# A change to a kernel

A Trainium2 kernel in Tile. Each change is traced through the code before it is run; then its result is given, and at the end why.

## The inputs

From the reference program:

~~~python
D_MODEL = 1024
BATCH = 1
SEQ = 512
DEPTH = 2
N_MIXERS = 2
N_GLA_LAYERS = (DEPTH + 1) // 2
N_SWA_LAYERS = DEPTH // 2
GLA_HEADS = 4
GLA_DK = D_MODEL // 2
GLA_DV = D_MODEL
GLA_HK = GLA_DK // GLA_HEADS
GLA_HV = GLA_DV // GLA_HEADS
GLA_GATE_RANK = 16
GLA_GATE_NORMALIZER = 16.0
GLA_CHUNK = 64
GLA_IN = 2 * GLA_DK + 2 * GLA_DV + GLA_GATE_RANK
SWA_HEAD_DIM = 64
SWA_Q_HEADS = D_MODEL // SWA_HEAD_DIM
SWA_GROUP = 8
SWA_KV_HEADS = SWA_Q_HEADS // SWA_GROUP
SWA_WINDOW = 128
SWA_BLOCK = SWA_WINDOW
SWA_IN = (SWA_Q_HEADS + 2 * SWA_KV_HEADS) * SWA_HEAD_DIM
D_FF = 4 * D_MODEL
NORM_EPS = 1e-6
POOL_WINDOWS = (2, 4, 8, 16)
POOL_GROUP = D_MODEL // 8
POOL_WIDTH = POOL_GROUP * len(POOL_WINDOWS)
SSM_D_INNER = D_MODEL
SSM_HEAD_DIM = 64
SSM_HEADS = SSM_D_INNER // SSM_HEAD_DIM
SSM_GROUPS = 2
SSM_STATE = 128
SSM_CONV = 4
SSM_CHUNK = 128
SSM_CONV_DIM = SSM_D_INNER + 2 * SSM_GROUPS * SSM_STATE
EVEN_IN = POOL_WIDTH + SSM_D_INNER + SSM_CONV_DIM + SSM_HEADS
def setup_inputs(seed=0):
    out = dict(first_inputs(seed))
    for name, value in second_inputs(seed + 1).items():
        if name != "x":
            out[name + "_2"] = value
    return out
def setup_inputs(seed=0):
    import zlib
    import numpy as np
    out = dict(_drawn_inputs(seed))
    spreads = {}
    factors = {'gla_b_gate_up': 8.0,
     'swa_sinks': 7.274,
     'pool_scale_2': 3.714,
     'conv_b_2': 8.0,
     'd_skip_2': 8.0,
     'ssm_norm_w_2': 4.522,
     'q_norm_w_2': 8.0,
     'kv_norm_w_2': 5.023,
     'fgate_b_2': 29.944}
    for name, (base, spread) in spreads.items():
        noise = np.random.default_rng([zlib.crc32(name.encode()), seed]).standard_normal(out[name].shape)
        drawn = base * np.exp(spread * noise) if base else spread * noise
        out[name] = __import__('jax').numpy.asarray(drawn.astype(out[name].dtype))
    for name, factor in factors.items():
        out[name] = (out[name] * factor).astype(out[name].dtype)
    return out
~~~

## The kernel

This version passes the check below. Parts that the changes do not touch are left out, as marked.

~~~python
import numpy as np
import concourse.bass as bass
import concourse.tile as tile
from concourse import mybir
F32 = mybir.dt.float32
BF16 = mybir.dt.bfloat16
F32R = mybir.dt.float32r
U32 = mybir.dt.uint32
AF = mybir.ActivationFunctionType
ALU = mybir.AluOpType
P, T, D, NT = 128, 512, 1024, 4
NEG = -1.0e30
ALPHA = 4.0 ** 0.25
GLA_IN, SWA_IN, EVEN_IN, ODD_IN, DFF, DFF2 = 3088, 1280, 3088, 2344, 4096, 2816
def _consts():
# ... lines 16 to 25 left out
    add = lambda keep: np.where(keep, 0.0, NEG).astype(np.float32)
# ... lines 27 to 140 left out
class Net:
    def __init__(self, tc, I, out, weights, stack):
        self.tc, self.nc, self.I, self.out, self.W = tc, tc.nc, I, out, weights
        pool = lambda name, bufs, **k: stack.enter_context(tc.tile_pool(name=name, bufs=bufs, **k))
        self.pw = pool("w", 1)
        self.ps = pool("ps", 4, space=bass.MemoryType.PSUM)
# ... lines 147 to 156 left out
        self.ident = self.c("ident")
# ... lines 158 to 171 left out
    def bank(self, tag):
        return self.ps.tile([P, 512], F32, tag=tag, name=self.nm("ps" + tag), bufs=4)
    def big(self, dt=F32R):
        return self.pw.tile([P, 8, T], dt, tag="T", name=self.nm("T"), bufs=6)
    def s(self, dt=F32):
        return self.pw.tile([P, 512], dt, tag="s", name=self.nm("s"), bufs=8)
    def w(self, dt=F32):
        return self.pw.tile([P, 512], dt, tag="w", name=self.nm("w"), bufs=12)
    def sm(self, n=16, bufs=12):
        return self.pw.tile([P, 16], F32, tag="sm", name=self.nm("sm"), bufs=bufs)[:, :n]
    def junk(self):
        return self.pw.tile([P, 512], BF16, tag="junk", name=self.nm("junk"), bufs=1)
    def small(self):
        b = self.pw.tile([P, 56], F32, tag="small", name=self.nm("small"), bufs=1)
# ... lines 186 to 188 left out
    def bcast(self, name):
        b = self.pw.tile([P, D], F32, tag="wb", name=self.nm("wb"), bufs=2)
        r = BROWS.index(name)
        self.nc.gpsimd.dma_start(b, self.I["bvec"][r : r + 1, :].to_broadcast([P, D]))
        return b
    def split(self, hi, lo, src, scale=None, bias=None):
        nc = self.nc
        if bias is not None:
            nc.scalar.activation(hi, src, AF.Identity, bias=bias)
            nc.vector.scalar_tensor_tensor(out=lo, in0=src, scalar=bias, in1=hi.bitcast(F32), op0=ALU.add, op1=ALU.subtract)
# ... lines 199 to 201 left out
        else:
            nc.scalar.copy(hi, src)
            nc.vector.tensor_tensor(out=lo, in0=src, in1=hi.bitcast(F32), op=ALU.subtract)
    def mm(self, out, a, b, first, last):
        self.nc.tensor.matmul(out, a, b, start=first, stop=last)
    def mm3(self, out, ah, al, bh, bl, first, last):
        self.mm(out, ah, bh, first, False)
        self.mm(out, ah, bl, False, False)
        self.mm(out, al, bh, False, last)
    def unit(self, stream, parts, l, rows, ku, scale=None):
        nc = self.nc
        off, w = self.W.block(stream, parts, l, rows, ku)
        n = ku * w
        raw = self.pw.tile([P, 1024], F32, tag="raw", name=self.nm("raw"), bufs=2)[:, :n]
        hi = self.pw.tile([P, 1024], F32R, tag="whi", name=self.nm("whi"), bufs=4)[:, :n]
        lo = self.pw.tile([P, 1024], F32R, tag="wlo", name=self.nm("wlo"), bufs=4)[:, :n]
        nc.sync.dma_start(raw, self.I["w_" + stream][off : off + P * n].rearrange("(p c) -> p c", p=P))
        if scale is None:
            self.split(hi, lo, raw)
        else:
            for k in range(ku):
                c = slice(k * w, (k + 1) * w)
                self.split(hi[:, c], lo[:, c], raw[:, c], scale=scale(rows[k * P] // P))
        return hi, lo, w
    def units(self, stream, parts, l, korder, scale=None, rowmap=None):
# ... lines 227 to 230 left out
        for i in range(0, len(korder), ku):
            ks = korder[i : i + ku]
            rows = np.concatenate([np.arange(k * P, (k + 1) * P) for k in ks])
            if rowmap is not None:
                rows = rowmap[rows]
            yield (ks,) + self.unit(stream, parts, l, rows, len(ks), scale)
    def gemm_a(self, stream, l, tiles, xT, evac, scale=None, halves=False, K=8, tag="g"):
# ... lines 238 to 242 left out
        if halves:
            us = list(us)
            xT.trace(2)
            for th in range(2):
                tok = slice(256 * th, 256 * th + 256)
                for i in range(0, N, 2):
                    b = self.bank("ga"[(i // 2) % 2])
                    for j in range(i, min(i + 2, N)):
                        r = b[: ws[j], 256 * (j - i) : 256 * (j - i) + 256]
                        for ks, wh, wl, w in us:
                            for q, k in enumerate(ks):
                                cc = slice(q * w + o[j], q * w + o[j + 1])
                                self.mm3(r, wh[:, cc], wl[:, cc], hi[:, k, tok], lo[:, k, tok], k == 0, k == K - 1)
# ... lines 256 to 259 left out
        bs = [self.bank(tag) for _ in tiles]
        for ks, wh, wl, w in us:
            def one(j, q, k):
                cc = slice(q * w + o[j], q * w + o[j + 1])
# ... lines 264 to 273 left out
    def gemm_b(self, stream, l, parts, xT, evac, scale=None, tokens=False, K=8, tag="g"):
# ... lines 275 to 277 left out
        def one(b, t, q, k, wh, wl, w):
            tok = slice(t * P, t * P + P)
            cc = slice(q * w, q * w + w)
            self.mm(b[:, :w], hi[:, k, tok], wh[:, cc], k == 0, False)
            self.mm(b[:, :w], hi[:, k, tok], wl[:, cc], False, False)
            self.mm(b[:, :w], lo[:, k, tok], wh[:, cc], False, k == K - 1)
        if tokens:
            us = list(us)
            xT.trace(2)
            for t in range(NT):
                b = self.bank("g")
# ... lines 289 to 294 left out
        bs = [self.bank(tag) for _ in range(NT)]
# ... lines 296 to 305 left out
    def out_gemm(self, stream, src, l, K, act, bound, scale=None, rowmap=None, order1=None):
        banks = {}
        for half in range(2):
# ... lines 309 to 311 left out
            bs = [self.bank("ga"[half]) for _ in range(NT)]
# ... lines 313 to 315 left out
            def one(t, k, q, wh, wl, w):
                ah, al = act(k, t)
                cc = slice(q * w, q * w + w)
                self.mm(bs[t], ah, wh[:, cc], k == order[0], False)
                self.mm(bs[t], ah, wl[:, cc], False, False)
                self.mm(bs[t], al, wh[:, cc], False, k == order[-1])
# ... lines 322 to 333 left out
    def units_late(self, stream, parts, l, korder, scale=None, rowmap=None):
        w = sum(len(c) for _, c in parts)
        ku = 1024 // w
        for i in range(0, len(korder), ku):
            ks = korder[i : i + ku]
            rows = np.concatenate([np.arange(k * P, (k + 1) * P) for k in ks])
            mapped = rows if rowmap is None else rowmap[rows]
# ... lines 341 to 347 left out
    def rstd(self, ss, n, eps, cols=1):
        r = self.sm(cols)
        self.nc.gpsimd.tensor_scalar(out=r, in0=ss, scalar1=1.0 / n, scalar2=eps, op0=ALU.mult, op1=ALU.add)
        r2 = self.sm(cols)
        self.nc.gpsimd.tensor_tensor(out=r2, in0=r, in1=self.half[:, :cols], op=ALU.pow)
        return r2
    def sumsq2(self, a, b):
        nc = self.nc
        ss = self.sm(2)
        for i, src in enumerate((a, b)):
            nc.scalar.activation(self.junk(), src, AF.Square, accum_out=ss[:, i : i + 1])
        s1 = self.sm(1)
        nc.gpsimd.tensor_tensor(out=s1, in0=ss[:, 0:1], in1=ss[:, 1:2], op=ALU.add)
        return self.rstd(s1, D, 1e-6)
    def to_xT(self, t, halves, xT):
        nc = self.nc
        hi, lo = xT
        tok = slice(t * P, t * P + P)
        for h in range(2):
            b = self.bank("ga"[h])
            for i in range(4):
                nc.tensor.transpose(b[:, i * P : i * P + P], halves[h][:, i * P : i * P + P], self.ident)
            ks = slice(4 * h, 4 * h + 4)
            self.split(hi[:, ks, tok], lo[:, ks, tok], b.rearrange("p (k c) -> p k c", k=4))
    def pre(self, t, xT, norm):
# ... lines 373 to 375 left out
        if norm:
            r = self.sumsq2(*hs)
            ys = []
            for h in range(2):
                y = self.w()
                nc.vector.tensor_scalar(out=y, in0=hs[h], scalar1=r, scalar2=None, op0=ALU.mult)
                ys.append(y)
            hs = ys
        xT.pend.append(lambda: self.to_xT(t, hs, xT))
    def post_rms(self, t, pa, pb, wb, bo=None):
        nc = self.nc
        hs = [pa, pb]
        if bo is not None:
            for h in range(2):
                f = self.w()
                nc.vector.tensor_tensor(out=f, in0=hs[h], in1=bo[:, 512 * h : 512 * h + 512], op=ALU.add)
                hs[h] = f
        r = self.sumsq2(*hs)
        for h in range(2):
            c = slice(512 * h, 512 * h + 512)
            m = self.w()
            nc.vector.scalar_tensor_tensor(out=m, in0=hs[h], scalar=r, in1=wb[:, c], op0=ALU.mult, op1=ALU.mult)
            nc.vector.tensor_tensor(out=self.x[t][:, c], in0=self.x[t][:, c], in1=m, op=ALU.add)
    def post_ln(self, t, pa, pb, g, b):
        nc = self.nc
        x = self.x[t]
        st = self.sm(12)
        for h, p in enumerate((pa, pb)):
            c = slice(512 * h, 512 * h + 512)
            nc.vector.scalar_tensor_tensor(out=x[:, c], in0=x[:, c], scalar=ALPHA, in1=p, op0=ALU.mult, op1=ALU.add)
            nc.vector.bn_stats(st[:, 6 * h : 6 * h + 6], x[:, c])
        mv = self.sm(2)
        nc.vector.bn_aggr(mv, st.rearrange("p (a b) -> p a b", a=2))
        r = self.rstd(mv[:, 1:2], 1.0, 1e-5)
        nc.vector.scalar_tensor_tensor(out=x, in0=x, scalar=mv[:, 0:1], in1=g, op0=ALU.subtract, op1=ALU.mult)
        nc.vector.scalar_tensor_tensor(out=x, in0=x, scalar=r, in1=b, op0=ALU.mult, op1=ALU.add)
# ... lines 412 to 429 left out
    def start(self, norm):
        xT = self.new_xT()
        for t in range(NT):
            (self.nc.scalar if t % 2 else self.nc.sync).dma_start(self.x[t], self.I["x"][t * P : t * P + P, :])
# ... lines 434 to 436 left out
    def ffn(self, xT, kind, l, post, nxt):
# ... lines 438 to 443 left out
        col = lambda n: np.arange(n * P, n * P + P)
        for g in range(8 if mlp else 11):
            if mlp:
                tiles = [("mlp_w_up", col(4 * g + j)) for j in range(4)]
# ... lines 448 to 451 left out
            else:
                tiles = [(s, col(2 * g + j)) for s in ("ffn_w_gate_2", "ffn_w_up_2") for j in range(2)]
# ... lines 454 to 462 left out
        bs = {(hf, t): self.bank("ga"[hf]) for hf in range(2) for t in range(NT)}
        def one(hf, t, k, ah, al, wh, wl):
            tok = slice(t * P, t * P + P)
            self.mm(bs[hf, t], ah[:, tok], wh, k == 0, False)
            self.mm(bs[hf, t], ah[:, tok], wl, False, False)
            self.mm(bs[hf, t], al[:, tok], wh, False, k == K - 1)
# ... lines 469 to 471 left out
        for i in range(K // 2):
            hl = []
            for k in (2 * i, 2 * i + 1):
                hh, ll = self.w(F32R), self.w(F32R)
                self.split(hh, ll, h(k))
                hl.append((hh, ll))
            rows = np.arange(2 * i * P, 2 * i * P + 2 * P)
            for hf in range(2):
                wh, wl, w = self.unit(stream, [(src, np.arange(512) + 512 * hf)], l, rows, 2)
                for q in range(2):
                    a = (2 * i + q, hl[q][0], hl[q][1], wh[:, q * w : q * w + w], wl[:, q * w : q * w + w])
                    if i >= K // 2 - 2:
                        late.append((hf, a))
# ... lines 485 to 492 left out
    def gla(self, xT, post, nxt):
# ... lines 494 to 498 left out
        nc.gpsimd.dma_start(wraw, self.I["wg3"])
        w3 = self.w(F32R)
        nc.scalar.copy(w3, wraw)
# ... lines 502 to 510 left out
        def ev_glr(j, b, t0, t1):
            nc.scalar.copy(g3[0:16], b)
            nc.scalar.copy(g3[64:80], b)
            nc.vector.tensor_tensor(out=g3[32:48], in0=b, in1=g3[0:16].bitcast(F32), op=ALU.subtract)
        def gates():
            la = []
            for t in range(NT):
                z = self.bank("a")
                self.mm(z, g3[:, t * P : t * P + P], w3, True, True)
                a = self.w()
                nc.scalar.activation(a, z, AF.Abs)
                nc.scalar.activation(a, a, AF.Exp, scale=-1.0)
                nc.scalar.activation(a, a, AF.Ln, bias=one)
                nc.vector.scalar_tensor_tensor(out=a, in0=z, scalar=0.0, in1=a, op0=ALU.min, op1=ALU.subtract)
                la.append(a)
            for h in range(4):
                b = self.bank("a")
                for t in range(NT):
                    self.mm(b[:, t * P : t * P + P], la[t][:, h * P : h * P + P], self.c("tri64"), True, True)
                E[h], Ei[h] = self.s(), self.s()
                nc.scalar.activation(E[h], b, AF.Exp)
                nc.scalar.activation(Ei[h], b, AF.Exp, scale=-1.0)
                dec[h] = self.sm(8)
                nc.gpsimd.tensor_copy(dec[h], E[h].rearrange("p (n c) -> p n c", c=64)[:, :, 63])
        def ev_qk(names):
            def ev(j, b, t0, t1):
                kind, h = names[j]
                if kind == "q":
                    nc.vector.scalar_tensor_tensor(out=E[h], in0=b, scalar=float(128 ** -0.5), in1=E[h], op0=ALU.mult, op1=ALU.mult)
# ... lines 540 to 545 left out
        def v_half(i, tokens=False):
            def ev(t, b):
                nc.scalar.copy(vv[:, t, 512 * i : 512 * i + 512], b)
# ... lines 549 to 553 left out
        def head(h):
            qd, ki = E[h], Ei[h]
            hc = slice(256 * h, 256 * h + 256)
            ke = self.w()
            r64 = lambda a: a.rearrange("p (n c) -> p n c", c=64)
            nc.gpsimd.tensor_tensor(out=r64(ke), in0=r64(ki), in1=dec[h].unsqueeze(2).to_broadcast([P, 8, 64]), op=ALU.mult)
            qz = []
            for c in range(2):
# ... lines 562 to 564 left out
                nc.gpsimd.tensor_copy(v4(z), v4(qd))
                qz.append(z)
            b = self.bank("a")
            for t in range(NT):
                nc.tensor.transpose(b[:, t * P : t * P + P], ke[:, t * P : t * P + P], self.ident)
            keT = self.w()
            nc.scalar.copy(keT, b)
            S = [self.w() for _ in range(4)]
            Sn = lambda n: S[(n - 1) // 2][:, ((n - 1) % 2) * 256 : ((n - 1) % 2) * 256 + 256]
            for n in range(7):
                if n % 2 == 0:
                    b = self.bank("a")
                r = b[:, (n % 2) * 256 : (n % 2) * 256 + 256]
                rows = slice(64 * (n % 2), 64 * (n % 2) + 64)
                self.mm(r, keT[rows, (n // 2) * P : (n // 2) * P + P], vv[rows, n // 2, hc], True, True)
                if n == 0:
                    nc.scalar.copy(Sn(1), r)
                else:
                    nc.vector.scalar_tensor_tensor(out=Sn(n + 1), in0=Sn(n), scalar=dec[h][:, n : n + 1], in1=r, op0=ALU.mult, op1=ALU.add)
            b = self.bank("a")
            for t in range(NT):
                self.mm(b[:, t * P : t * P + P], ki[:, t * P : t * P + P], qd[:, t * P : t * P + P], True, True)
            at = self.w()
            nc.gpsimd.memset(at, 0.0)
            r4 = lambda a: a.rearrange("p (t c) -> p t c", t=NT)
            nc.vector.copy_predicated(r4(at), self.c("tri64").bitcast(U32).unsqueeze(1).to_broadcast([P, NT, P]), r4(b))
            ss = self.sm(4)
            obs = []
            for t in range(NT):
                if t % 2 == 0:
                    ob = self.bank("a")
                    obs.append(ob)
                r = ob[:, (t % 2) * 256 : (t % 2) * 256 + 256]
                tok = slice(t * P, t * P + P)
                self.mm(r, at[:, tok], vv[:, t, hc], True, False)
                if t > 0:
                    self.mm(r, qz[0][:, tok], Sn(2 * t), False, False)
                self.mm(r, qz[1][:, tok], Sn(2 * t + 1), False, True)
                nc.scalar.activation(self.junk()[:, :256], r, AF.Square, accum_out=ss[:, t : t + 1])
            r_ = self.rstd(ss, 256, 1e-6, 4)
            on = []
            for t in range(NT):
                if t % 2 == 0:
                    on.append(self.w())
                c = slice((t % 2) * 256, (t % 2) * 256 + 256)
                nc.vector.scalar_tensor_tensor(out=on[-1][:, c], in0=obs[t // 2][:, c], scalar=r_[:, t : t + 1], in1=gg[:, t, hc], op0=ALU.mult, op1=ALU.mult)
            for j in range(2):
                b = self.bank("a")
                for t in range(NT):
                    c0 = (t % 2) * 256 + j * P
                    nc.tensor.transpose(b[:, t * P : t * P + P], on[t // 2][:, c0 : c0 + P], self.ident)
# ... lines 616 to 632 left out
    def swa(self, xT, post, nxt):
# ... lines 634 to 636 left out
        small = self.small()
        nsink = self.sm()
        nc.vector.tensor_scalar(out=nsink, in0=small[:, 0:16], scalar1=-1.0, scalar2=None, op0=ALU.mult)
# ... lines 640 to 642 left out
        def ev(names):
            def f(j, b, t0, t1):
                n = names[j]
                if n == "k":
                    self.split(kh[:, t0:t1], kl[:, t0:t1], b, bias=self.v("swab", 8))
                elif n == "v":
                    vT = self.w()[:, : t1 - t0]
                    nc.scalar.activation(vT, b, AF.Identity, bias=self.v("swab", 9))
                    p = self.bank("a")[:, : t1 - t0]
                    for c in range(0, t1 - t0, P):
                        nc.tensor.transpose(p[:, c : c + P], vT[:, c : c + P], self.ident)
                    self.split(vh[:, t0:t1], vl[:, t0:t1], p)
                else:
                    self.split(qh[:, n, t0:t1], ql[:, n, t0:t1], b, bias=self.v("swab", n))
            return f
# ... lines 658 to 664 stand in the diff
                p = self.s()
                ps.append(p)
                k0 = max(b - 1, 0) * P
                nk = b * P + P - k0
                for hh in range(2):
                    rows = slice(64 * hh, 64 * hh + 64)
                    r = bk[:, 256 * hh : 256 * hh + nk]
                    pr = p[:, 256 * hh : 256 * hh + nk]
                    qs = slice(b * P, b * P + P)
                    self.mm3(r, qh[rows, j, qs], ql[rows, j, qs], kh[rows, k0 : k0 + nk], kl[rows, k0 : k0 + nk], True, True)
# ... lines 675 to 677 left out
                    nc.vector.tensor_tensor_reduce(out=v(pr), in0=v(r), in1=m, scale=-0.125, scalar=nsink[:, 2 * j + hh : 2 * j + hh + 1],
                                                   op0=ALU.add, op1=ALU.min, accum_out=nm[:, i : i + 1])
                    nc.scalar.activation(pr, pr, AF.Exp, scale=-1.0, bias=nm[:, i : i + 1], accum_out=den[:, i : i + 1])
            es = self.sm(8)
            nc.vector.tensor_tensor(out=es.rearrange("p (b h) -> p b h", h=2), in0=nm.rearrange("p (b h) -> p b h", h=2),
                                    in1=small[:, 2 * j : 2 * j + 2].unsqueeze(1).to_broadcast([P, 4, 2]), op=ALU.add)
            nc.scalar.activation(es, es, AF.Exp)
            nc.vector.tensor_tensor(out=den, in0=den, in1=es, op=ALU.add)
            nc.vector.reciprocal(den, den)
            for b in range(4):
                for hh in range(2):
# ... lines 689 to 694 stand in the diff
                bk = self.bank("a")
                for hh in range(2):
                    c0 = 256 * hh
                    nc.tensor.transpose(bk[:, c0 : c0 + P], ps[kt][:, c0 + (P if kt else 0) : c0 + (P if kt else 0) + P], self.ident)
                    if kt < 3:
                        nc.tensor.transpose(bk[:, c0 + P : c0 + 256], ps[kt + 1][:, c0 : c0 + P], self.ident)
                pth, ptl = self.w(F32R), self.w(F32R)
                v = lambda a: a.rearrange("p (a c) -> p a c", a=2)[:, :, :nq]
                self.split(v(pth), v(ptl), v(bk))
                ks = slice(kt * P, kt * P + P)
                for hh in range(2):
                    r = o[hh][:, kt * P : kt * P + nq]
                    c = slice(256 * hh, 256 * hh + nq)
                    self.mm(r, vh[:, ks], pth[:, c], kt == 0, False)
                    self.mm(r, vh[:, ks], ptl[:, c], False, False)
                    self.mm(r, vl[:, ks], pth[:, c], False, kt == 3)
            for hh in range(2):
# ... lines 712 to 725 stand in the diff
        return xT2
    def even(self, xT, post, nxt):
        nc = self.nc
        src = "even_w_in_2"
        ar = np.arange
        small = self.small()
        tm = lambda a: a.rearrange("p a c -> p (a c)").rearrange("p (t c) -> p t c", t=NT)
        h8 = lambda a: a.rearrange("p (e c) -> p e c", c=64)
        b8 = lambda a: a.unsqueeze(2).to_broadcast([P, 8, 64])
        z, xs, ub = tm(self.big(F32)), None, None
        cst = self.w(F32R)
        identr, evmr, selr = cst[:, 0:128], cst[:, 128:256], cst[:64, 256:272]
        nc.gpsimd.memset(cst.bitcast(F32), 0.0)
        nc.scalar.copy(identr, self.ident)
        nc.scalar.copy(evmr, self.c("evm"))
        nc.scalar.copy(selr, self.c("sel")[:64])
        st = self.w(F32R)
# ... lines 743 to 750 stand in the diff
                nc.scalar.activation(z[:, t, 512 * i : 512 * i + 512], b, AF.Silu)
            self.gemm_b("ev_in", 0, [(src, 512 + 512 * i + ar(512))], xT, ev, tokens=tokens)
        def ev_dt(b):
            d = self.w()
            nc.scalar.activation(d[:16], b, AF.Identity, bias=self.v("dtb", 0)[:16])
            p = self.bank("a")
            for t in range(NT):
                nc.tensor.transpose(p[:, 16 * t : 16 * t + 16], d[:16, t * P : t * P + P], self.ident[:16, :16])
# ... lines 759 to 761 left out
            nc.scalar.activation(u, u, AF.Exp, scale=-1.0)
            V.tensor_scalar(out=s, in0=u, scalar1=2.0, scalar2=None, op0=ALU.add)
# ... lines 764 to 767 left out
            for n in (15, 13, 11, 9, 7, 5, 3):
                V.scalar_tensor_tensor(out=da, in0=da, scalar=1.0 / n, in1=u, op0=ALU.add, op1=ALU.mult)
            V.scalar_tensor_tensor(out=da, in0=da, scalar=1.0, in1=s, op0=ALU.add, op1=ALU.mult)
            V.tensor_scalar(out=u, in0=p[:, :64], scalar1=0.0, scalar2=0.5, op0=ALU.max, op1=ALU.mult)
            V.tensor_tensor(out=dt, in0=da, in1=u, op=ALU.add)
            V.tensor_scalar(out=dt, in0=dt, scalar1=2.0, scalar2=None, op0=ALU.mult)
            al = self.sm()
            nc.scalar.activation(al, small[:, 40:56], AF.Exp)
            r4 = lambda a: a.rearrange("p (t h) -> p t h", t=NT)
            V.scalar_tensor_tensor(out=r4(da), in0=r4(dt), scalar=-1.0, in1=al.unsqueeze(1).to_broadcast([P, NT, 16]), op0=ALU.mult, op1=ALU.mult)
            p = self.bank("a")
            acs, tot = p[:, 0:64], p[:, 64:128]
            self.mm(acs, self.c("tri"), da, True, True)
            self.mm(tot, self.c("ones").to_broadcast([P, P]), da, True, True)
            nc.scalar.activation(eacs, acs, AF.Exp)
            nc.scalar.activation(cd, tot, AF.Exp)
            V.tensor_scalar(out=nacs, in0=acs, scalar1=-1.0, scalar2=None, op0=ALU.mult)
            V.tensor_tensor(out=dst, in0=tot, in1=nacs, op=ALU.add)
            nc.scalar.activation(dst, dst, AF.Exp)
            p = self.bank("a")
            for t in range(NT):
                self.mm(p[:16, t * P : t * P + P], da[:, 16 * t : 16 * t + 16], self.c("tri"), True, True)
            nc.scalar.copy(st[0:16], p[:16])
            nc.vector.tensor_tensor(out=st[32:48], in0=p[:16], in1=st[0:16].bitcast(F32), op=ALU.subtract)
        def conv(n, b, out):
            nc.scalar.activation(out, b, AF.Identity, scale=self.v("convw", 36 + n), bias=self.v("convb", n))
            for i in (1, 2, 3):
                nc.vector.scalar_tensor_tensor(out=out[:, i:], in0=b[:, : T - i], scalar=self.v("convw", 12 * (3 - i) + n), in1=out[:, i:], op0=ALU.mult, op1=ALU.add)
            nc.scalar.activation(out, out, AF.Silu)
        def ev(names):
            def f(j, b, t0, t1):
                nonlocal xs, ub
# ... lines 800 to 802 left out
                elif n[0] == "B":
# ... lines 804 to 806 left out
                    p = self.bank("a")
                    for t in range(NT):
                        nc.tensor.transpose(p[:, t * P : t * P + P], Bm[g][:, t * P : t * P + P], self.ident)
                    Bt[g] = self.s()
                    nc.scalar.copy(Bt[g], p)
                elif n[0] == "C":
                    g = int(n[1])
                    Cm[g] = self.s()
                    conv(10 + g, b, Cm[g])
                    p = self.bank("a")
                    for t in range(NT):
                        c = slice(t * P, t * P + P)
                        self.mm(p[:, c], Bm[g][:, c], Cm[g][:, c], True, True)
                    cbT[g] = self.w()
                    nc.scalar.copy(cbT[g], p)
                elif n[0] == "x":
                    i = int(n[1])
                    if xs is None:
                        xs = tm(self.big(F32))
                    y = self.w()
                    conv(i, b, y)
                    p = self.bank("a")
                    for t in range(NT):
                        nc.tensor.transpose(p[:, t * P : t * P + P], y[:, t * P : t * P + P], self.ident)
                    nc.scalar.copy(xs[:, :, i * P : i * P + P], p.rearrange("p (t c) -> p t c", t=NT))
                else:
                    if ub is None:
                        ub = self.big(F32)
                    nc.scalar.copy(ub[:, int(n[1])], b)
            return f
        def proj(names):
            base = {"u": 0, "x": 1536, "B": 2560, "C": 2816}
# ... lines 839 to 844 stand in the diff
                cur = ub[:, g]
                for i in range(g + 1):
                    sh = 1 << i
                    nx = ub[:, 4 + (i + g) % 4]
                    nc.gpsimd.tensor_tensor(out=nx[:, sh:], in0=cur[:, sh:], in1=cur[:, : T - sh], op=ALU.add)
                    nc.gpsimd.tensor_copy(nx[:, :sh], cur[:, :sh])
                    cur = nx
                nc.vector.tensor_tensor(out=cur[:, :w_], in0=cur[:, :w_], in1=self.c("inv")[:, :w_], op=ALU.mult)
                nc.vector.tensor_scalar(out=cur[:, w_:], in0=cur[:, w_:], scalar1=1.0 / w_, scalar2=None, op0=ALU.mult)
                nc.vector.tensor_tensor(out=cur, in0=cur, in1=ub[:, g], op=ALU.subtract)
                p = self.bank("a")
# ... lines 856 to 928 stand in the diff
            tok = slice(t * P, t * P + P)
            return (yp[:, k, tok], yp[:, 4 + k, tok]) if k < 4 else (yT[0][:, k - 4, tok], yT[1][:, k - 4, tok])
        self.out_gemm("ev_out", "even_w_out_2", 0, 12, act, bound, scale=lambda k: self.v("evout", k), order1=list(range(4, 12)) + list(range(4)))
        return xT2
    def odd(self, xT, post, nxt):
        nc = self.nc
        src = "odd_w_in_2"
        ar = np.arange
        small = self.small()
        cst = self.w(F32R)
        selr, NF = cst[:, 0:16], self.w(F32R)
        nc.scalar.copy(selr, self.c("sel"))
# ... lines 941 to 947 left out
        def rope(a, tmp, t, n):
            a4 = a.rearrange("p n (two c) -> p n two c", two=2)
            t4 = tmp.rearrange("p (n two c) -> p n two c", n=n, two=2)
            b = lambda v: v.unsqueeze(1).unsqueeze(1).to_broadcast([P, n, 2, 16])
# ... lines 952 to 954 left out
            nc.vector.tensor_tensor(out=a4[:, :, 1], in0=a4[:, :, 1], in1=t4[:, :, 0], op=ALU.add)
        def ev_c(t, b):
            tok = slice(t * P, t * P + P)
            nc.vector.tensor_tensor(out=lf[:, 8 * t : 8 * t + 8], in0=b[:, 288:296], in1=small[:, 32:40], op=ALU.add)
            nc.scalar.copy(kr[:, t], b[:, 256:288])
            rope(kr[:, t : t + 1], sc[:, 192 + 32 * t : 224 + 32 * t], t, 1)
            ss = self.sm(1)
            nc.scalar.activation(self.junk()[:, :256], b[:, :256], AF.Square, accum_out=ss)
            r = self.rstd(ss, 256, 1e-6)
            c = self.w()
            nc.vector.tensor_scalar(out=c[:, :256], in0=b[:, :256], scalar1=r, scalar2=None, op0=ALU.mult)
            p = self.bank("a")
            for k in range(2):
                nc.tensor.transpose(p[:, k * P : k * P + P], c[:, k * P : k * P + P], self.ident)
            for k in range(2):
                self.split(ck[k][:, tok], ck[2 + k][:, tok], p[:, k * P : k * P + P])
        def fgate():
            nc.scalar.activation(lt, lf, AF.Abs)
            nc.scalar.activation(lt, lt, AF.Exp, scale=-1.0)
            nc.scalar.activation(lt, lt, AF.Ln, bias=self.c("ones"))
            nc.vector.scalar_tensor_tensor(out=lf, in0=lf, scalar=0.0, in1=lt, op0=ALU.min, op1=ALU.subtract)
            p = self.bank("a")
            for t in range(NT):
                for u in range(t + 1):
                    rhs = self.c("tri") if u == t else self.c("ones").to_broadcast([P, P])
                    self.mm(p[:8, t * P : t * P + P], lf[:, 8 * u : 8 * u + 8], rhs, u == 0, u == t)
# ... lines 981 to 986 stand in the diff
                n = b * P + P
                bk = self.bank("a")[:, :n]
                if decay is not None:
                    rr = slice(row, row + 64)
                    self.mm(bk, selr[rr, decay : decay + 1].to_broadcast([64, P]), NF[rr, :n], True, False)
                self.mm3(bk, *q(b), *k(n), decay is None, True)
                p = self.s()[:, :n]
                ps.append(p)
                nc.vector.tensor_tensor_reduce(out=p, in0=bk, in1=self.cam(n), scale=-scale, scalar=3.0e38, op0=ALU.add, op1=ALU.min,
                                               accum_out=nm[:, b : b + 1])
                nc.scalar.activation(p, p, AF.Exp, scale=-1.0, bias=nm[:, b : b + 1], accum_out=den[:, b : b + 1])
# ... lines 998 to 1003 stand in the diff
                n = T - kt * P
                bk = self.bank("a")[:, :n]
                for b in range(kt, NT):
                    nc.tensor.transpose(bk[:, (b - kt) * P : (b - kt) * P + P], ps[b][:, kt * P : kt * P + P], self.ident)
                ph, pl = self.w(F32R)[:, :n], self.w(F32R)[:, :n]
                self.split(ph, pl, bk)
                vh, vl = v(kt)
                self.mm3(o[:m, kt * P :], vh, vl, ph, pl, kt == 0, kt == NT - 1)
            self.split(out[0], out[1], o[row : row + 64])
        fq = fk = fv = None
# ... lines 1014 to 1019 left out
        fq, fk, fv = self.big(), self.big(), self.big()
        for kind, base in (("q", 0), ("k", 512)):
            self.gemm_a("od_in", 0, [(src, base + P * i + ar(P)) for i in range(4)], xT,
                        lambda j, b, t0, t1, kind=kind: ev_fox((kind, j), b, t0, t1))
        self.gemm_b("od_in", 0, [(src, 1024 + ar(512))], xT, lambda t, b: self.split(fv[:, t], fv[:, 4 + t], b))
        oF = self.big()
        for h in range(8):
            r = 64 * (h % 2)
            rows, i = slice(r, r + 64), h // 2
# ... lines 1029 to 1035 stand in the diff
            nc.scalar.activation(self.junk(), b, AF.Square, accum_out=ss)
            r = self.rstd(ss, 512, 1e-6)
            c = self.w()
            nc.vector.tensor_scalar(out=c, in0=b, scalar1=r, scalar2=None, op0=ALU.mult)
            cqs.append(c)
        self.gemm_b("od_in", 0, [(src, 1544 + ar(512))], xT, ev_cq)
        cq = self.big()
        for t in range(NT):
            p = self.bank("g")
            for k in range(4):
                nc.tensor.transpose(p[:, k * P : k * P + P], cqs[t][:, k * P : k * P + P], self.ident)
            tok = slice(t * P, t * P + P)
            self.split(cq[:, 0:4, tok], cq[:, 4:8, tok], p.rearrange("p (k c) -> p k c", k=4))
        mv = self.big()
        oM = self.big()
# ... lines 1051 to 1053 left out
        for gr in range(2):
            q_, k_ = self.big(), self.big()
            def heads_T(dst, y, t):
                p = self.bank("g")
                for i in range(4):
                    nc.tensor.transpose(p[:96, i * P : i * P + P], y[:, 96 * i : 96 * i + 96], self.ident)
                tok = slice(t * P, t * P + P)
                self.split(dst[:96, 0:4, tok], dst[:96, 4:8, tok], p[:96].rearrange("p (k c) -> p k c", k=4))
            def ev_k(t, b):
                y = self.w()
                y3 = y[:, :384].rearrange("p (n c) -> p n c", n=4)
                nc.scalar.copy(y3[:, :, :64], b.rearrange("p (n c) -> p n c", n=4))
                nc.scalar.copy(y3[:, :, 64:], kr[:, t].unsqueeze(1).to_broadcast([P, 4, 32]))
                heads_T(k_, y, t)
            def ev_q(t, b):
                y = self.w()
                nc.scalar.copy(y[:, :384], b)
# ... lines 1071 to 1074 left out
            self.gemm_b("uq", 0, [("w_uq_2", 384 * gr + ar(384))], cqT, ev_q, scale=qn, K=4)
            if gr == 0:
                vcols = np.concatenate([128 * h + 64 + ar(64) for h in range(8)])
                self.gemm_b("ukv", 0, [("w_ukv_2", vcols)], ckT(2), lambda t, b: self.split(mv[:, t], mv[:, 4 + t], b), scale=kvn, K=2)
            for i in range(4):
                h = 4 * gr + i
                r = 64 * (h % 2)
                rows, j = slice(r, r + 64), h // 2
# ... lines 1083 to 1089 stand in the diff
            o = oF if k < 4 else oM
            return o[:, k % 4, tok], o[:, 4 + k % 4, tok]
        self.out_gemm("od_out", "odd_w_out_2", 0, 8, act, bound, order1=[6, 7, 0, 1, 2, 3, 4, 5])
        return xT2
def _arrays(x):
    x = {k: np.asarray(v) for k, v in x.items()}
    return {"x": np.ascontiguousarray(x["x"].reshape(T, D)), "consts": CONSTS, "cvec": _cvec(x), "bvec": _bvec(x),
            "wg3": _wg3(x), "poolw": np.ascontiguousarray(x["pool_w_2"][0].transpose(1, 0, 2).reshape(P, 512))}, x
# ... lines 1098 to 1103 left out
def _program(net, parts):
    xT = net.start(parts[0] in ("gla", "mlp0", "swa", "mlp1"))
    L = {"gla": lambda xT, n: net.gla(xT, ("rms", "mixpost0"), n),
# ... lines 1107 to 1113 left out
    for i, p in enumerate(parts):
        n = "end" if i + 1 == len(parts) else "norm" if parts[i + 1] in ("mlp0", "swa", "mlp1") else "plain"
        xT = L[p](xT, n)
ALL = ["gla", "mlp0", "swa", "mlp1", "even", "ffn0", "odd", "ffn1"]
def kernel(**inputs):
# ... lines 1119 to 1123 left out
    I = {}
    for k, a in arrays.items():
        I[k] = nc.dram_tensor("in_" + k, a.shape, mybir.dt.from_np(a.dtype), kind="ExternalInput").ap()
    for st in STREAMS:
        I["w_" + st] = nc.dram_tensor("in_w_" + st, (_wsize(st),), F32, kind="ExternalInput").ap()
    out = nc.dram_tensor("out", (T, D), F32, kind="ExternalOutput").ap()
    weights = Weights()
    with tile.TileContext(nc) as tc, ExitStack() as stack:
        _program(Net(tc, I, out, weights, stack), ALL)
# ... lines 1133 to 1136 left out
~~~

## The check

Each version is built for the chip and then run in the instruction-level simulator with its race detector on. The run must end, and the outputs must be finite and agree with the reference within bounds. A version can fail by a data race, a semaphore race, a deadlock, NaN or inf, wrong values, a read of memory that it has not written, or a refusal by the build. The simulator fills memory that was never written with NaN and refuses most reads of bytes that still belong to an earlier tile. Tile gives a tile its slot at its first write; tiles of one tag take their slots in the order in which the code first writes them, while other ready work may be reordered; a deadlock over slots is found when the kernel is built. The race detector takes semaphore waits and drains, with what follows from them, as order. Queue order serves between TensorE's matmuls and transposes, except in the row-tile case below; on another engine it does not order a compute instruction's write after an earlier compute instruction's read, whatever the distance. It also counts as data races, when nothing orders them, two engines on one PSUM bank and 32-partition quadrant, reads included; two matmuls from different row tiles of one tiling mode into one bank and quadrant; and two Pool instructions in which different Q7 cores both read or both write the same 16 partitions, the cores being counted from each operand's start partition. A wait on an engine's compute instruction covers its earlier compute instructions. Most reads of SBUF or PSUM bytes last written under another tensor's name are refused, padding included.

## Change 1, to the kernel above

~~~diff
--- before.py
+++ after.py
@@ -658,7 +658,8 @@
         def proj(names, halves=False):
             cols = lambda n: SWA_K if n == "k" else SWA_V if n == "v" else SWA_Q[n]
             self.gemm_a("swa_in", 0, [(src, cols(n)) for n in names], xT, ev(names), scale, halves=halves)
-        def pair(j):
+        done = {}
+        def scores(j):
             ps, nm, den = [], self.sm(8), self.sm(8)
             for b in range(4):
                 bk = self.bank("a")
@@ -689,6 +690,9 @@
                     i = 2 * b + hh
                     pr = ps[b][:, 256 * hh : 256 * hh + (256 if b else P)]
                     nc.vector.tensor_scalar(out=pr, in0=pr, scalar1=den[:, i : i + 1], scalar2=None, op0=ALU.mult)
+            done[j] = ps
+        def values(j):
+            ps = done.pop(j)
             o = [self.bank("a") for _ in range(2)]
             for kt in (0, 2, 1, 3):
                 nq = 256 if kt < 3 else P
@@ -712,14 +716,19 @@
                 rows = slice(64 * hh, 64 * hh + 64)
                 self.split(oT[0][rows, j], oT[1][rows, j], o[hh][rows])
         proj(["k", "v", 0, 1], halves=True)
-        pair(0)
-        pair(1)
+        scores(0)
+        scores(1)
+        values(0)
         proj([2, 3, 4, 5])
         for j in range(2, 6):
-            pair(j)
+            scores(j)
+            values(j - 1)
         proj([6, 7])
-        pair(6)
-        pair(7)
+        scores(6)
+        values(5)
+        scores(7)
+        values(6)
+        values(7)
         bound, xT2 = self.bounder(post, nxt)
         act = lambda k, t: (oT[0][:, k, t * P : t * P + P], oT[1][:, k, t * P : t * P + P])
         self.out_gemm("swa_out", "swa_w_out", 0, 8, act, bound, rowmap=SWA_ROWS, order1=[7, 6, 0, 1, 2, 3, 4, 5])
@@ -743,8 +752,6 @@
         nc.gpsimd.memset(st.bitcast(F32), 0.0)
         sc = self.w()
         dt, da, nacs, eacs, dst, cd, t0_, t1_ = [sc[:, 64 * i : 64 * i + 64] for i in range(8)]
-        pw = self.w()
-        nc.gpsimd.dma_start(pw, self.I["poolw"])
         Bm, Cm, Bt, cbT, prev = {}, {}, {}, {}, {}
         def z_half(i, tokens=False):
             def ev(t, b):
@@ -839,6 +846,8 @@
             cols = lambda n: 3072 + ar(16) if n == "dt" else base[n[0]] + P * int(n[1]) + ar(P)
             self.gemm_a("ev_in", 0, [(src, cols(n)) for n in names], xT, ev(names))
         def pools():
+            pw = self.w()
+            nc.gpsimd.dma_start(pw, self.I["poolw"])
             yp = self.big()
             for g in range(4):
                 w_ = 2 << g
@@ -856,73 +865,93 @@
                 self.mm(p, pw[:, g * P : g * P + P], cur, True, True)
                 self.split(yp[:, g], yp[:, 4 + g], p)
             return yp
-        def chunk(t):
+        quads, ssq = {}, {}
+        def decays(t, g):
             tok = slice(t * P, t * P + P)
-            ss = self.sm(2)
-            ys = []
-            for g in range(2):
-                gc = slice(512 * g, 512 * g + 512)
-                col = lambda a: a[:, 16 * t + 8 * g : 16 * t + 8 * g + 8]
-                xdt, dx, xd = self.w(), self.w(), self.w()
-                nc.vector.tensor_tensor(out=h8(xdt), in0=h8(xs[:, t, gc]), in1=b8(col(dt)), op=ALU.mult)
-                nc.gpsimd.tensor_tensor(out=h8(xd), in0=h8(xs[:, t, gc]), in1=b8(small[:, 16 + 8 * g : 24 + 8 * g]), op=ALU.mult)
-                if t < NT - 1:
-                    nc.gpsimd.tensor_tensor(out=h8(dx), in0=h8(xdt), in1=b8(col(dst)), op=ALU.mult)
-                yb = self.bank("a")
-                for qd in range(2):
-                    b = self.bank("a")
-                    r4 = lambda a: a.rearrange("p (e c) -> p e c", e=4)
-                    self.mm(r4(b), identr, evmr.unsqueeze(1).to_broadcast([P, 4, P]), True, False)
-                    for e in range(4):
-                        hd = 8 * g + 4 * qd + e
-                        self.mm(b[:, e * P : e * P + P], selr[:, hd : hd + 1].to_broadcast([64, P]), st[:64, tok], False, e == 3)
-                    L = self.w()
-                    for e in range(4):
-                        i = 16 * t + 8 * g + 4 * qd + e
-                        nc.scalar.activation(L[:, e * P : e * P + P], b[:, e * P : e * P + P], AF.Exp, bias=nacs[:, i : i + 1])
-                    nc.vector.tensor_tensor(out=r4(L), in0=r4(L), in1=cbT[g][:, tok].unsqueeze(1).to_broadcast([P, 4, P]), op=ALU.mult)
-                    for e in range(4):
-                        c = slice(64 * (4 * qd + e), 64 * (4 * qd + e) + 64)
-                        self.mm(yb[:, c], L[:, e * P : e * P + P], xdt[:, c], True, True)
-                y = self.w()
-                if t > 0:
-                    yo = self.bank("a")
-                    self.mm(yo, Cm[g][:, tok], prev[g], True, True)
-                    nc.vector.tensor_tensor(out=h8(y), in0=h8(yo), in1=b8(col(eacs)), op=ALU.mult)
-                    nc.gpsimd.tensor_tensor(out=xd, in0=xd, in1=y, op=ALU.add)
-                if t < NT - 1:
-                    sb = self.bank("a")
-                    self.mm(sb, Bt[g][:, tok], dx, True, True)
-                    if t == 0:
-                        prev[g] = self.s()
-                        nc.scalar.copy(prev[g], sb)
-                    else:
-                        nc.vector.tensor_tensor(out=h8(prev[g]), in0=h8(prev[g]), in1=b8(col(cd)), op=ALU.mult)
-                        nc.vector.tensor_tensor(out=prev[g], in0=prev[g], in1=sb, op=ALU.add)
-                nc.vector.tensor_tensor(out=y, in0=yb, in1=xd, op=ALU.add)
-                nc.vector.tensor_tensor(out=y, in0=y, in1=z[:, t, gc], op=ALU.mult)
-                nc.scalar.activation(self.junk(), y, AF.Square, accum_out=ss[:, g : g + 1])
-                ys.append(y)
+            gc = slice(512 * g, 512 * g + 512)
+            col = lambda a: a[:, 16 * t + 8 * g : 16 * t + 8 * g + 8]
+            r4 = lambda a: a.rearrange("p (e c) -> p e c", e=4)
+            Ls = []
+            for qd in range(2):
+                b = self.bank("a")
+                self.mm(r4(b), identr, evmr.unsqueeze(1).to_broadcast([P, 4, P]), True, False)
+                for e in range(4):
+                    hd = 8 * g + 4 * qd + e
+                    self.mm(b[:, e * P : e * P + P], selr[:, hd : hd + 1].to_broadcast([64, P]), st[:64, tok], False, e == 3)
+                L = self.w()
+                for e in range(4):
+                    i = 16 * t + 8 * g + 4 * qd + e
+                    nc.scalar.activation(L[:, e * P : e * P + P], b[:, e * P : e * P + P], AF.Exp, bias=nacs[:, i : i + 1])
+                nc.vector.tensor_tensor(out=r4(L), in0=r4(L), in1=cbT[g][:, tok].unsqueeze(1).to_broadcast([P, 4, P]), op=ALU.mult)
+                Ls.append(L)
+            xdt, dx = self.w(), None
+            nc.vector.tensor_tensor(out=h8(xdt), in0=h8(xs[:, t, gc]), in1=b8(col(dt)), op=ALU.mult)
+            if t < NT - 1:
+                dx = self.w()
+                nc.gpsimd.tensor_tensor(out=h8(dx), in0=h8(xdt), in1=b8(col(dst)), op=ALU.mult)
+            nc.gpsimd.tensor_tensor(out=h8(xs[:, t, gc]), in0=h8(xs[:, t, gc]), in1=b8(small[:, 16 + 8 * g : 24 + 8 * g]), op=ALU.mult)
+            quads[t, g] = Ls, xdt, dx
+        def chunk(t, g):
+            tok = slice(t * P, t * P + P)
+            gc = slice(512 * g, 512 * g + 512)
+            col = lambda a: a[:, 16 * t + 8 * g : 16 * t + 8 * g + 8]
+            Ls, xdt, dx = quads.pop((t, g))
+            xd, y = xs[:, t, gc], z[:, t, gc]
+            if t > 0:
+                yo = self.bank("a")
+                self.mm(yo, Cm[g][:, tok], prev[g], True, True)
+                tmp = self.w()
+                nc.vector.tensor_tensor(out=h8(tmp), in0=h8(yo), in1=b8(col(eacs)), op=ALU.mult)
+                nc.gpsimd.tensor_tensor(out=xd, in0=xd, in1=tmp, op=ALU.add)
+            if t < NT - 1:
+                sb = self.bank("a")
+                self.mm(sb, Bt[g][:, tok], dx, True, True)
+                if t == 0:
+                    prev[g] = self.s()
+                    nc.scalar.copy(prev[g], sb)
+                else:
+                    nc.vector.tensor_tensor(out=h8(prev[g]), in0=h8(prev[g]), in1=b8(col(cd)), op=ALU.mult)
+                    nc.vector.tensor_tensor(out=prev[g], in0=prev[g], in1=sb, op=ALU.add)
+            yb = self.bank("a")
+            for e in range(8):
+                c = slice(64 * e, 64 * e + 64)
+                self.mm(yb[:, c], Ls[e // 4][:, (e % 4) * P : (e % 4) * P + P], xdt[:, c], True, True)
+            nc.vector.tensor_tensor(out=xd, in0=yb, in1=xd, op=ALU.add)
+            nc.vector.tensor_tensor(out=y, in0=xd, in1=y, op=ALU.mult)
+            if g == 0:
+                ssq[t] = self.sm(2)
+            nc.scalar.activation(self.junk(), y, AF.Square, accum_out=ssq[t][:, g : g + 1])
+        def normed(t):
+            tok = slice(t * P, t * P + P)
             s1 = self.sm(1)
-            nc.gpsimd.tensor_tensor(out=s1, in0=ss[:, 0:1], in1=ss[:, 1:2], op=ALU.add)
+            nc.gpsimd.tensor_tensor(out=s1, in0=ssq[t][:, 0:1], in1=ssq[t][:, 1:2], op=ALU.add)
             r = self.rstd(s1, 1024, 1e-6)
             for g in range(2):
-                nc.vector.tensor_scalar(out=ys[g], in0=ys[g], scalar1=r, scalar2=None, op0=ALU.mult)
+                y = z[:, t, 512 * g : 512 * g + 512]
+                nc.vector.tensor_scalar(out=y, in0=y, scalar1=r, scalar2=None, op0=ALU.mult)
                 b = self.bank("a")
                 for i in range(4):
-                    nc.tensor.transpose(b[:, i * P : i * P + P], ys[g][:, i * P : i * P + P], self.ident)
+                    nc.tensor.transpose(b[:, i * P : i * P + P], y[:, i * P : i * P + P], self.ident)
                 ks = slice(4 * g, 4 * g + 4)
                 self.split(yT[0][:, ks, tok], yT[1][:, ks, tok], b.rearrange("p (k c) -> p k c", k=4))
+        def ssm(g):
+            decays(0, g)
+            for t in range(NT):
+                if t + 1 < NT:
+                    decays(t + 1, g)
+                chunk(t, g)
         z_half(0, tokens=True)
         proj(["dt", "B0", "B1"])
-        proj(["u0", "u1", "u2", "u3"])
         proj(["C0", "C1", "x0", "x1"])
-        proj(["x2", "x3", "x4", "x5"])
-        proj(["x6", "x7"])
+        proj(["x2", "x3", "u0", "u1"])
+        ssm(0)
+        proj(["x4", "x5", "x6", "x7"])
         z_half(1)
+        ssm(1)
+        proj(["u2", "u3"])
         yT = self.new_xT()
         for t in range(NT):
-            chunk(t)
+            normed(t)
         yp = pools()
         bound, xT2 = self.bounder(post, nxt)
         def act(k, t):
@@ -981,6 +1010,7 @@
             for r in (0, 64):
                 nc.scalar.activation(NF[r : r + 8], p[:8], AF.Copy, scale=-8.0)
                 nc.vector.scalar_tensor_tensor(out=NF[r + 32 : r + 40], in0=p[:8], scalar=-8.0, in1=NF[0:8].bitcast(F32), op0=ALU.mult, op1=ALU.subtract)
+        wait = []
         def head(q, k, v, scale, out, row, decay=None):
             ps, nm, den = [], self.sm(4), self.sm(4)
             for b in range(NT):
@@ -998,6 +1028,10 @@
             nc.vector.reciprocal(den, den)
             for b in range(NT):
                 nc.vector.tensor_scalar(out=ps[b], in0=ps[b], scalar1=den[:, b : b + 1], scalar2=None, op0=ALU.mult)
+            wait.append(lambda: values(ps, v, out, row))
+            if len(wait) > 1:
+                wait.pop(0)()
+        def values(ps, v, out, row):
             o = self.bank("a")
             m = 64 if row == 0 else P
             for kt in range(NT):
@@ -1029,7 +1063,8 @@
             vc = slice(64 * h, 64 * h + 64) if r == 0 else slice(P * i, P * i + P)
             head(lambda b: (fq[rows, i, b * P : b * P + P], fq[rows, 4 + i, b * P : b * P + P]),
                  lambda n: (fk[rows, i, :n], fk[rows, 4 + i, :n]),
-                 lambda t: (fv[:, t, vc], fv[:, 4 + t, vc]), 0.125, (oF[rows, i], oF[rows, 4 + i]), r, decay=h)
+                 lambda t, vc=vc: (fv[:, t, vc], fv[:, 4 + t, vc]), 0.125, (oF[rows, i], oF[rows, 4 + i]), r, decay=h)
+        wait.pop(0)()
         cqs = []
         def ev_cq(t, b):
             ss = self.sm(1)
@@ -1083,7 +1118,8 @@
                 vc = slice(64 * h, 64 * h + 64) if r == 0 else slice(P * j, P * j + P)
                 head(lambda b: (q_[:96, i, b * P : b * P + P], q_[:96, 4 + i, b * P : b * P + P]),
                      lambda n: (k_[:96, i, :n], k_[:96, 4 + i, :n]),
-                     lambda t: (mv[:, t, vc], mv[:, 4 + t, vc]), float(96 ** -0.5), (oM[rows, j], oM[rows, 4 + j]), r)
+                     lambda t, vc=vc: (mv[:, t, vc], mv[:, 4 + t, vc]), float(96 ** -0.5), (oM[rows, j], oM[rows, 4 + j]), r)
+        wait.pop(0)()
         bound, xT2 = self.bounder(post, nxt)
         def act(k, t):
             tok = slice(t * P, t * P + P)
~~~

### Trace

1. Hunks in order.
- swa `pair` becomes `scores(j)`, four `s` tiles stored in `done[j]`, and `values(j)`, `a` banks and `w` pairs. The calls are staggered.
- even: `pw` and its DMA move from the top into `pools`.
- even: `chunk(t)` becomes `decays(t, g)`, `chunk(t, g)`, `normed(t)` and `ssm(g)`. `xd` and `y` become slices of `xs` and `z`. `ssq[t]` is an `sm` tile held from one g to the other. The projections are regrouped.
- odd: `head` queues its value half in `wait`; `vc=vc` is bound; `wait.pop(0)()` follows both head loops.

2. swa, `s` slots (`bufs=8`). `scores(0)` takes 4 and `scores(1)` takes 4, so 8 are held; `values(0)` frees 4. `proj([2, 3, 4, 5])` evacuates through `split` into qh/ql and takes no `s`. j=2: `scores(2)` brings 8, `values(1)` frees 4. j=5: `scores(5)`, then `values(4)`. End: `scores(6)` beside 5, `values(5)`, `scores(7)`, `values(6)`, `values(7)`. The live count never exceeds 8, and each freeing `values` stands before the next `scores` in code order. Every j from 0 to 7 is popped once. Lines 640 to 642, which create kh, kl, vh and vl, are left out; if those used tag `s` the count would be 12, but no printed line shows that.

3. swa, `a` banks (4). In `scores` each bk is freed once both `tensor_tensor_reduce` calls have read it, which needs a p slot, available by step 2, and for the first call a slot for nm. `values` holds o[0] and o[1] plus a rotating bk, so 3 or 4. Nothing holds an `a` bank across the split into two functions, because `ps` lies in SBUF.

4. swa, names. `values` uses `ps`, `o`, `kt`, `nq`, `vh`, `vl` and `oT`, and it defines its own `v` and `rows`. nm, den and es are consumed in `scores`; the normalisation `pr *= den` stands before `done[j] = ps`. `values(0)` needs vh from `proj(["k", "v", 0, 1])`, already issued. For j=5, q comes from `proj([2, 3, 4, 5])`; 6 and 7 follow `proj([6, 7])`. No read precedes its write.

5. even, data order. `ssm(0)` reads `xs[:, t, 0:512]`, which is x0 to x3. x0 and x1 come in the second proj and x2 and x3 in the third, both before it. `z[:, t, 0:512]` comes from `z_half(0)`; Bm, Bt, Cm, cbT, dt, nacs and st come from the first two projs. `ssm(1)` needs x4 to x7 and `z_half(1)`, both issued before. u2 and u3 come before `pools`. `ub` is created by `u0` in the third proj, and all four slices are written before being read.

6. even, values in place. In `decays`, `xdt` reads `xs[:, t, gc]` before the Pool op multiplies the same slice by `small`. Does that write race with Vector's earlier read? Both touch one tile, and Tile tracks the WAR dependence and emits the wait. `tmp` replaces the old y, xd + tmp goes back into xs, then yb + xd, then times z: the old formula in the old order. `yo` reads prev before prev is scaled by cd. At t=0 `prev[g]` is written by the copy before the read at t=1. At t=3 `dx` is None and is not read. The add `in0=yb, in1=xd` has one PSUM input, as the Trainium skill's PSUM page demands of a Vector instruction.

7. even, `w` slots (`bufs=12`). Long holds printed: cst, st, sc, cbT[0], cbT[1], so 5. `decays(0)` takes L, L, xdt, dx: 9. `decays(1)` takes L, L, xdt: 12, and its dx is the 13th. Can that block for ever? `chunk(0)` takes no `w` tile, because t=0 skips tmp. Its sb matmul frees dx(0), and yb frees both L and xdt. None of these depends on dx(1), so dx(1) gets a slot.

8. Middle trip. With dx(1) placed and chunk(0) done, 9 are held. `decays(2)` takes L, L, xdt: 12; dx(2) is the 13th and tmp of `chunk(1)` the 14th in first-write order. dx(2) needs one release: sb(1) reads dx(1) and needs no tmp, so dx(1) is freed. tmp needs another: yb(1) reads Ls(1) and xdt(1), again without tmp, so three are freed. TensorE's order yo, sb, yb never waits on tmp. Had yb been issued into yo's bank it would have closed a cycle, but the banks are separate.

9. `a` banks on that trip: the two b of `decays(2)` are freed by Exp into L, whose slots exist. yo is held until tmp, sb until prev's add, yb until xd's add: 3 of 4. Last trip: `decays(3)` takes 3, giving 12; tmp of `chunk(2)` needs one release, from sb or yb of that chunk, which go ahead. `chunk(3)` has slack.

10. even, other tags. `s`: Bm, Bt and Cm for two g make 6, plus prev[0] and prev[1]: 8. `sm`: ssq[0..3] hold 4 of 12. `T`: xT 2, z, xs, ub make 5 until the last proj; then yT 2 with z, xs and ub, and yp as the sixth; xs and xT are done by then. `pw` is one `w` tile, written by its DMA before the matmul that reads it.

11. even, PSUM bits. In yb, eight matmuls write disjoint 64-column slices, each with start and stop. A later start clears bits but not data, and nothing accumulates there. The b bank keeps one start followed by four adds.

12. even, weights. The regrouped names keep 272, then 512 three times, then 256 columns: the same total. Lines of `Weights` are left out.

13. odd, closures. The deferred value function receives ps, v, out and row as arguments. `out` is a tuple evaluated at the call; `vc` is bound by default; fv and mv are not rebound while a call is pending. q and k run at once, so i, rows and h are current. Each loop ends with one pop, so 8 of 8 values run before `cqs`, and before `out_gemm` reads oM.

14. odd, `s` slots: head 0 holds 4, head 1 brings 8, then values(0) frees 4 before head 2. Across gr=0 to 1, four stay held while `ev_k` and `ev_q` print only `w`. ck, sc and lf come from lines left out. `T`: xT 2, fq, fk, fv, oF make 6; later cq, mv, oM, q_, k_, oF make 6. oM's first write still precedes gr=1's q_ and k_, whose slots come free after head 3's scores.

15. Weighing. No printed line gives a race, an unwritten read, a changed sum or an illegal operand. The tightest new access is the 13th and 14th `w` tile in `ssm`, closed by `self.mm(sb, Bt[g][:, tok], dx, True, True)` and the yb matmuls, which free slots without tmp. What remains is `s` occupancy, at exactly 8 in swa and odd, with some allocations unprinted. If a fault exists it would be a slot deadlock at build; the forecast is a pass.

Verdict before the run: it passes the check (chance of passing: 80 in 100).

### Result

The version passed the check.

## Why change 1 passed

A near version was refused by the build:

~~~text
AssertionError: matmul output partition dimension mismatch: expected 128 (lhsT free dimension), but got 64
  line 1031, in <lambda>: wait.append(lambda: values(ps, v, out, row))
  line 1045, in values: self.mm3(o[:m, kt * P :], vh, vl, ph, pl, kt == 0, kt == NT - 1)
  line 208, in mm3: self.mm(out, ah, bh, first, False)
  line 206, in mm: self.nc.tensor.matmul(out, a, b, start=first, stop=last)
~~~

From that version to this one:

~~~diff
--- before.py
+++ after.py
@@ -1064,5 +1064,5 @@
             head(lambda b: (fq[rows, i, b * P : b * P + P], fq[rows, 4 + i, b * P : b * P + P]),
                  lambda n: (fk[rows, i, :n], fk[rows, 4 + i, :n]),
-                 lambda t: (fv[:, t, vc], fv[:, 4 + t, vc]), 0.125, (oF[rows, i], oF[rows, 4 + i]), r, decay=h)
+                 lambda t, vc=vc: (fv[:, t, vc], fv[:, 4 + t, vc]), 0.125, (oF[rows, i], oF[rows, 4 + i]), r, decay=h)
         wait.pop(0)()
         cqs = []
@@ -1119,5 +1119,5 @@
                 head(lambda b: (q_[:96, i, b * P : b * P + P], q_[:96, 4 + i, b * P : b * P + P]),
                      lambda n: (k_[:96, i, :n], k_[:96, 4 + i, :n]),
-                     lambda t: (mv[:, t, vc], mv[:, 4 + t, vc]), float(96 ** -0.5), (oM[rows, j], oM[rows, 4 + j]), r)
+                     lambda t, vc=vc: (mv[:, t, vc], mv[:, 4 + t, vc]), float(96 ** -0.5), (oM[rows, j], oM[rows, 4 + j]), r)
         wait.pop(0)()
         bound, xT2 = self.bounder(post, nxt)
~~~

The change makes `head` run its value half one call late: `wait.append(lambda: values(ps, v, out, row))`, popped when the next head has appended. `q` and `k` are still called at once; only `v` outlives its loop trip. The easiest break is therefore a loop name inside `v`, and `lambda t, vc=vc:` keeps it right by fixing `vc` when the lambda is made.

The near version lacked that default. At h=0, r is 0, `vc` is `slice(0, 64)` and `m = 64`. At h=1, r is 64 and `vc` becomes `slice(P * i, P * i + P)` with i=0, 128 columns wide. `values` for h=0 then runs with its own row, m=64, but h=1's `vc`: lhsT has 128 free columns and the output is `o[:64, ...]`. The message says exactly this, "expected 128 (lhsT free dimension), but got 64", through `values` and `mm3`. The fox loop comes first in the code, so it likely raised; the second loop has the same flaw (not run).

The kernel before the change used the same lambda safely because `head` called it before the trip ended. The deciding rule is Python's late binding of closures, seen in the code; the message adds the shape rule. The other arguments (`ps`, `out`, `row`) are bound per call, and `fv` and `mv` are not rebound meanwhile.

On a chip. No chip run of this version is shown, and a pass in the simulator leaves that open.

The trace in hindsight. The forecast was right. Step 13 decided it: "`vc` is bound by default" names precisely what the near version lost; "i, rows and h are current" held in both versions. The recounts hold: 5 long-held `w` tiles, 12 after the first three of `decays(1)`, dx as the 13th and tmp as the 14th in step 8; 272, three times 512 and 256 columns in step 12. Step 15 called the `w` slots the tightest new access and left `s` occupancy as the remaining risk, whereas the near version failed at the closure of step 13. The pass settles the open doubt of steps 2 and 14 about `s` tiles in left-out lines: the build found no slot deadlock.

To carry over. When a change defers a closure past its loop trip, list every name that the body reads late and check that each is bound as a default or argument, or is not reassigned before the call.
